# Transformer layer with mixed attention heads and a gated convolutional feed-forward block

A Trainium2 kernel in Tile, and a series of changes to it. Each change is traced through the code, then its result is given.

The kernel writes its instructions from Python generator tasks that a `Clock` with a cost model interleaves between the matmuls, under `tc.manual_schedule()`, so the order of the calls is the order on each engine's queue. Every weight product is three fp32r matmuls on high and low parts, which ScalarE and VectorE split from weights that are streamed through a few `wr` and `ld` slots. While the last attention heads run and after them, `project_ab` stores partial sums in `xab_dram`; then `xp` is closed, and `tx`, `tp` and `tr` take the right side of SBUF. `projected` reloads those sums, adds the last part of the projection, and builds the `TH`/`TL` operands through the `xb` and `sm` tiles for seven products per feed-forward unit. Tile adds the semaphores and slot waits, while flags in `ready` keep the calls in an order that the few slots can serve.

## The inputs

The reference program's inputs, by name, type and shape:

~~~text
x: float32 [1, 512, 2048]
attn_norm: float32 [1, 2048]
w_in: float32 [1, 2048, 5376]
a_q_gain: float32 [1, 64]
a_k_gain: float32 [1, 64]
a_sinks: float32 [1, 8]
c_q_gain: float32 [1, 64]
c_k_gain: float32 [1, 64]
rel_bias_table: float32 [32, 24]
mix_out_gain: float32 [1, 2048]
w_out: float32 [1, 2048, 2048]
ffn_norm: float32 [1, 2048]
w_up: float32 [1, 2048, 11264]
conv_w: float32 [1, 3, 11264]
conv_b: float32 [1, 11264]
w_down: float32 [1, 5632, 2048]
~~~

## The kernel

This version passes the check below. Parts that the changes do not touch are left out, as marked.

~~~python
import heapq
from contextlib import ExitStack
import numpy as np
import concourse.bass as bass
import concourse.tile as tile
from concourse import mybir
F32 = mybir.dt.float32
F32R = mybir.dt.float32r
AF = mybir.ActivationFunctionType
ALU = mybir.AluOpType
PSUM = bass.MemoryType.PSUM
DRAM = bass.MemoryType.DRAM
S = 512
HS = S // 2
D = 2048
KT = D // 128
NFF = 44
EPS = 1e-6
NEG = -1e30
SM_AG, SM_FG, SM_MG, SM_G4, SM_SINK, SM_CONV, SM_N = 0, 16, 32, 48, 52, 60, 60 + 88 * 4
C_ID, C_ONE, C_MASK, C_TRI = 0, 128, 256, 384
NB = 640
PAD = 152
GAP = (8, 10, 10)
MARGIN = 0.08
ORDER = "ACACACACCCCC"
MIX_ORDER = list(range(4, 8)) + list(range(4)) + list(range(8, 16))
class Engine:
    def __init__(self, clock, engine, cost):
        self.clock, self.engine, self.cost = clock, engine, cost
        self.free = 0.0
    def __getattr__(self, name):
        issue = getattr(self.engine, name)
        def timed(out, *args, **kwargs):
            res = issue(out, *args, **kwargs)
            n = int(np.prod(out.shape[1:]))
            self.free = max(self.free, self.clock.now()) + self.cost(name, n, args)
            self.clock.end = max(self.clock.end, self.free)
            return res
        return timed
def _pe_cost(name, n, args):
    if name == "transpose":
        return 0.09
    if args[0].dtype == F32:
        return 0.01 + 4 * n / 2400
    return (0.004 + n / 2400) if n >= 256 else 0.21
def _act_cost(name, n, args):
    return 0.22 + n / 1200
def _dve_cost(name, n, args):
    if name == "reciprocal":
        return 0.2 + n / 120
    return 0.2 + n / (1900 if name in ("tensor_scalar", "tensor_copy") else 960)
def _pool_cost(name, n, args):
    return 0.2 + n / 480
class Clock:
    def __init__(self):
        self.end = 0.0
        self.dma = 0.0
        self.count = 0
        self.queue = []
    def now(self):
        return self.pe.free
    def spawn(self, task):
        heapq.heappush(self.queue, (self.now(), self.count, task))
        self.count += 1
    def run(self):
        while self.queue and self.queue[0][0] <= self.now():
            task = heapq.heappop(self.queue)[2]
            self.end = 0.0
            try:
                wait = next(task)
            except StopIteration:
                continue
            wake = self.now() + wait if wait else max(self.end + MARGIN, self.now() + 0.01)
            heapq.heappush(self.queue, (wake, self.count, task))
            self.count += 1
    def idle(self):
        self.pe.free = max(self.pe.free, self.queue[0][0]) + 0.01
        self.run()
    def drain(self):
        while self.queue:
            self.idle()
def program(tc, xT, w_in, w_out, w_up, w_down, small, table, consts, onehot, lognum, out):
# ... lines 84 to 90 left out
    def load(dst, src):
        nc.sync.dma_start(dst, src)
        clock.dma = max(clock.dma, clock.now()) + int(np.prod(dst.shape)) * 4 / 250e3
        clock.end = max(clock.end, clock.dma + 2.2)
        return clock.dma + 2.2
    def together(tasks):
        left = [len(tasks)]
        def part(task):
            yield from task
            left[0] -= 1
        for task in tasks:
            spawn(part(task))
        while left[0]:
            yield 0.1
    with ExitStack() as ctx:
        cp = ctx.enter_context(tc.tile_pool(name="cp", bufs=1))
        wp = ctx.enter_context(tc.tile_pool(name="wp", bufs=2))
        ep = ctx.enter_context(tc.tile_pool(name="ep", bufs=1, side="right"))
        xctx = ctx.enter_context(ExitStack())
        xp = xctx.enter_context(tc.tile_pool(name="xp", bufs=1, side="right"))
        ps = ctx.enter_context(tc.tile_pool(name="ps", bufs=1, space=PSUM))
        dp = ctx.enter_context(tc.tile_pool(name="dp", bufs=1, space=DRAM))
        ctx.enter_context(tc.manual_schedule())
        o_dram = dp.tile([KT, 128, S], F32, name="o_dram")
        mix_dram = dp.tile([8, 2, 128, S], F32, name="mix_dram")
        xab_dram = dp.tile([KT, 128, S], F32, name="xab_dram")
        xm_dram = dp.tile([KT, 128, S], F32, name="xm_dram")
        g_dram = dp.tile([NFF, 128, S], F32, name="g_dram")
        rb = dp.tile([24, NB], F32, name="rb")
        sm = cp.tile([128, SM_CONV], F32, name="sm")
        cst = cp.tile([128, C_TRI], F32, name="cst")
        ident = cst[:, C_ID:C_ID + 128]
        ones = cst[:, C_ONE:C_ONE + 128]
        trir = cp.tile([128, 128], F32R, name="trir")
        r1 = cp.tile([128, S], F32, name="r1")
        few = cp.tile([128, 6], F32, name="few")
        epsc, onec, gp = few[:, :1], few[:, 1:2], few[:, 2:]
        pad = cp.tile([128, PAD], F32, name="pad")
        gacc = [cp.tile([128, S], F32, name="gacc", bufs=2) for _ in range(2)]
        gacc.append(gacc[1])
        total = {"pj": 2, "s": 4, "po": 1, "c": 1, "qs": 3, "st": 9, "akv": 4, "vt": 2, "av": 1, "strip": 2,
                 "sc": 3, "pt": 6, "sq": 6, "o": 2, "mx": 3, "dn": 3, "nm": 3, "es": 2,
                 "tq": 3, "acc": 1}
        shapes = {"sc": [128, 1280], "pt": [128, 1664], "vt": [128, 4, 2, 2, 64], "av": [128, 4, 2, 2, 64],
                  "mx": [128, 4], "dn": [128, 4], "nm": [128, 4], "es": [128, 4]}
        free = {tag: list(range(n)) for tag, n in total.items()}
        held = {}
        waiting = {tag: [] for tag in total}
        def grab(pool, tag, n=1, dtype=F32):
            tiles = []
            for x in range(n):
                i = free[tag].pop(0)
                kind = dtype[x] if isinstance(dtype, list) else dtype
                t = pool.tile(shapes.get(tag, [128, S]), kind, name=f"{tag}{i}", bufs=1)
                held[id(t)] = tag, i, t
                tiles.append(t)
            return tiles if n > 1 else tiles[0]
        def take(pool, tag, n=1, dtype=F32):
            me = object()
            waiting[tag].append(me)
            while len(free[tag]) < n or waiting[tag][0] is not me:
                yield 0.1
            waiting[tag].pop(0)
            return grab(pool, tag, n, dtype)
        def back(slots, wait):
            yield wait
            for tag, i, _ in slots:
                free[tag].append(i)
        def give(*tiles):
            slots = [held.pop(id(t)) for t in tiles]
            spawn(back(slots, max(clock.end - clock.now(), 0.01)))
        b_units = [(10 + p, 6 + p, 14 + p) for p in range(4)]
        c_units = [(26 + p, 18 + p, 34 + p) for p in range(8)]
# ... lines 164 to 169 left out
        stream += [w_in[2 * t + i] for i in range(2) for t in tiles_in[-2:]]
        stream += [w_out[2 * m] for m in range(KT)] + [w_out[2 * m + 1] for m in range(KT)]
        stream += ["a11", "p"]
        at = {"load": 0, "split": 0, "use": 0}
        got, raws, parts = {}, {}, {}
        ready = {}
        def load_next():
            i = at["load"]
            if i < len(stream):
                if isinstance(stream[i], str):
                    arrival = fetch(0, stream[i])
                    raws[i] = got[0, stream[i]], arrival
                else:
                    piece = wp.tile([128, stream[i].shape[1]], F32, name="wr", bufs=3)
                    raws[i] = piece, load(piece, stream[i])
                at["load"] = i + 1
        def split_next():
            i = at["split"]
            if i // 2 < len(stream):
                at["split"] = i + 1
                piece, arrival = raws[i // 2]
                n = piece.shape[1] // 2
                spawn(split(piece[:, i % 2 * n:i % 2 * n + n], arrival, i))
        def split(piece, arrival, key):
            hi = wp.tile([128, piece.shape[1]], F32R, name="wh", bufs=4)
            lo = wp.tile([128, piece.shape[1]], F32R, name="wl", bufs=4)
            if arrival > clock.now():
                yield arrival - clock.now()
            scalar.copy(hi, piece)
            yield
            vector.tensor_sub(lo, piece, hi.bitcast(F32))
            parts[key] = hi, lo
            if key in range(1, 2 * len(stream), 2):
                load_next()
        def mm3(pt, hi, lo, k, act, first, last):
            c = slice(k * 128, (k + 1) * 128)
            tensor.matmul(pt, hi[:, c], act[0], start=first, stop=False)
            tensor.matmul(pt, hi[:, c], act[1], start=False, stop=False)
            tensor.matmul(pt, lo[:, c], act[0], start=False, stop=last)
        def begin():
            while not free["pj"]:
                idle()
            return grab(ps, "pj")
        def accumulate(pt, acts, ks, each=None, first=True, last=True):
            half = min(len(acts), 8) // 2
            for k in ks:
                while acts[k] not in ready:
                    idle()
                if k % half == 0:
                    while at["use"] not in parts:
                        idle()
                    hi, lo = parts.pop(at["use"])
                    at["use"] += 1
                    split_next()
                mm3(pt, hi, lo, k % half, ready[acts[k]], first and k == 0, last and k == len(acts) - 1)
                if each:
                    each(k)
                clock.run()
        def product(acts, after):
            pt = begin()
            accumulate(pt, acts, range(len(acts)))
            spawn(after(pt))
            clock.run()
        rows = ["sq"]
        def rstd(pool, ss, n):
            y, a = yield from take(pool, rows[0], 2)
            scalar.activation(y, ss, AF.Ln, bias=epsc, scale=1.0 / n)
            scalar.activation(y, y, AF.Exp, scale=-0.5)
            yield
            gpsimd.tensor_mul(a, y, y)
            yield
            vector.scalar_tensor_tensor(a, ss, n * EPS, a, op0=ALU.add, op1=ALU.mult)
            give(ss)
            vector.scalar_tensor_tensor(a, a, -3.0 * n, y, op0=ALU.add, op1=ALU.mult)
            give(y)
            return a
        def row_rstd(pool, acc, n, r, minus=None):
            ss = yield from take(ps, "c")
            tensor.matmul(ss, ones, acc, start=True, stop=True)
            yield
            a = yield from rstd(pool, ss, n)
            vector.tensor_scalar(r, a, -1.0 / (2 * n), None, op0=ALU.mult)
            if minus is not None:
                vector.tensor_scalar(minus, a, 1.0 / (2 * n), None, op0=ALU.mult)
            give(a)
        def sumsq(pool, acc, t, first):
            if first:
                scalar.activation(acc, t, AF.Square)
                return
            sq = yield from take(pool, rows[0])
            scalar.activation(sq, t, AF.Square)
            yield
            gpsimd.tensor_add(acc, acc, sq)
            give(sq)
        def pair(pool, tag, bufs):
            return [pool.tile([128, S], F32R, name=tag, bufs=bufs) for _ in range(2)]
        def scaled_split(t, gain, hi, lo):
            scalar.activation(hi, t, AF.Copy, scale=gain)
            vector.scalar_tensor_tensor(lo, t, gain, hi.bitcast(F32), op0=ALU.mult, op1=ALU.subtract)
            return hi, lo
        nc.scalar.preload_act_table_set("natural_log_exp_and_others")
        vector.memset(pad, 0.0)
        vector.memset(ep.tile([128, 120], F32, name="end"), 0.0)
        vector.memset(epsc, EPS)
        vector.memset(onec, 1.0)
        with ExitStack() as actx:
            ap = actx.enter_context(tc.tile_pool(name="ap", bufs=1))
            restr = ap.tile([128, 128], F32R, name="restr")
            bdr = ap.tile([128, 128], F32R, name="bdr")
            def strips():
                for head in strip_order:
                    g = yield from take(ap, "strip")
                    a = rb[head:head + 1, 0:1]
                    load(g, bass.AP(tensor=a.tensor, offset=a.offset, ap=[[1, 128], [1, S]]))
                    yield
                    ready["strip", head] = g
            strip_order = []
            def backwards(t):
                a = t[:, S - 1:S]
                return bass.AP(tensor=a.tensor, offset=a.offset, ap=[a.ap[0], [-1, S]])
            HALF = (slice(0, 64), slice(64, 128))
            def stacked(q, key):
                res = yield from take(ap, "st", 2, F32R)
                for h in range(2):
                    scalar.copy(res[h][HALF[h]], q[HALF[h]])
                yield
                for h in range(2):
                    vector.tensor_sub(res[h][HALF[1 - h]], q[HALF[h]], res[h][HALF[h]].bitcast(F32))
                give(q)
                yield
                ready[key] = res
# ... lines 301 to 317 left out
            def normed(gain, rev, shape, key):
                def task(pt):
                    while "r1" not in ready:
                        yield 0.1
                    q = yield from take(ap, "qs")
# ... lines 323 to 333 left out
                    ss = yield from take(ps, "c")
                    tensor.matmul(ss, bdr, hi, start=True, stop=False)
                    tensor.matmul(ss, bdr, lo, start=False, stop=True)
                    give(hi, lo)
                    yield
# ... lines 339 to 344 left out
            def scaled(scale, shape, key):
                def task(pt):
                    while "r1" not in ready:
                        yield 0.1
                    q = yield from take(ap, "qs")
                    vector.scalar_tensor_tensor(q, pt, scale, r1, op0=ALU.mult, op1=ALU.mult)
                    give(pt)
                    yield
                    yield from shape(q, key)
                return task
# ... lines 355 to 377 left out
            def head_out(po, h, o):
                a, b = HALF[h], HALF[1 - h]
                t = yield from take(ap, "sq")
                scalar.copy(t[a], po[b])
                yield
                vector.tensor_add(o[a], po[a], t[a])
                give(t, po)
            def softmax_head(q, dup, vt, h, o, head, sinks, window):
# ... lines 386 to 400 left out
                def logits(i, off, n):
                    pt = yield from take(ps, "s")
                    w = max(n, 256)
                    c0 = min(128 * (3 - i), 256)
                    qb = q[:, i * 128:(i + 1) * 128]
                    tensor.matmul(pt[:, :w], qb, hh[:, c0:c0 + w], start=True, stop=False)
                    tensor.matmul(pt[:, :w], qb, ll[:, c0:c0 + w], start=False, stop=True)
                    vector.tensor_tensor_reduce(sc[:, off:off + n], pt[:, w - n:w], st[:, :n], 1.0, -3e38,
                                                   ALU.add, ALU.max, mx[:, i:i + 1])
                    give(pt)
                    yield
# ... lines 412 to 436 left out
                gpsimd.memset(pl[:, pad].bitcast(F32), 0.0)
                def place(t, i, n):
                    if window:
                        base, step = ((0, 128), (128, 128), (384, 128), (640, 256))[i]
                    else:
                        base, step = 128 * i, 384
                    b = t[:, base:base + 1]
                    return bass.AP(tensor=b.tensor, offset=b.offset, ap=[b.ap[0], [step, n // 128], [1, 128]])
# ... lines 445 to 474 left out
            BLK = [(0, 0, 512, 0), (1, 128, 384, 512), (2, 256, 256, 896), (3, 384, 128, 1152)]
            WIDE = [(0, 512, 0), (128, 384, 512), (256, 256, 896), (256, 256, 1408)]
# ... lines 477 to 558 left out
            left = {0: 4, 1: 4, 2: 8}
            def run_head(need, make, h, m, g, first):
                if h == 0:
                    outs[m] = yield from take(ap, "o")
# ... lines 563 to 581 left out
            def starter():
                while heads:
                    if running["n"] < 3 and clock.now() - running["last"] >= GAP[heads[0][4]] and \
                            all(k in ready for k in heads[0][0]):
                        running["n"] += 1
                        running["last"] = clock.now()
                        spawn(run_head(*heads.pop(0)))
                    yield 0.3
            def soft(head, sinks, window):
                def make(q, dup, vt, h, o):
                    return softmax_head(q[h], dup[h], vt, h, o, head, sinks, window)
                return make
            def stick(q, k, vt, h, o):
                return stick_head(q[h], k[h], vt, h, o)
# ... lines 596 to 630 left out
            def load_first(k):
                xs[k] = ap.tile([128, S], F32, name=f"st{k % 9}", bufs=1)
                load(xs[k], xT[k])
                if k == 0:
                    load(sm, small[:, :SM_CONV])
                if k % 2 == 0:
                    raw = wp.tile([128, 768], F32, name="wr", bufs=3)
                    for i, t in enumerate(b_units[0]):
                        c = k % 8 * 128
                        arrival = load(raw[:, 256 * i:256 * i + 256], w_in[2 * t + k // 8][:, c:c + 256])
                    fw[k] = raw, arrival
            def split_first(k):
                if k % 2 == 0:
                    for c in (0, 384):
                        spawn(split(fw[k][0][:, c:c + 384], fw[k][1], ("first", k, c)))
                    clock.run()
                ready[xg[k]] = scaled_split(xs[k], sm[:, SM_AG + k:SM_AG + k + 1], *pair(xp, "x", 32))
# ... lines 648 to 651 left out
            for c in (0, 384):
                hi = wp.tile([128, 384], F32R, name="wh", bufs=4)
                lo = wp.tile([128, 384], F32R, name="wl", bufs=4)
# ... lines 655 to 683 left out
            def bias_vectors():
# ... lines 685 to 687 left out
                tb = ap.tile([32, 24], F32, name="tb")
# ... lines 689 to 702 left out
            def matrices():
                sq = yield from take(ap, "sq")
                tri = sq[:, :384]
                load(tri, consts[:, C_TRI:C_TRI + 384])
                yield
                scalar.copy(trir, tri[:, :128])
                scalar.copy(bdr, tri[:, 128:256])
                scalar.copy(restr, tri[:, 256:])
                give(sq)
                for c in range(4):
                    vector.tensor_scalar(gp[:, c:c + 1], sm[:, SM_G4 + c:SM_G4 + c + 1],
                                            -1.0 / 128 * (0.125 if c % 2 == 0 else 1.0), None, op0=ALU.mult)
            def start():
                while any(t.gi_frame for t in squares):
                    yield 0.1
                yield from row_rstd(ap, acc, D, r1)
                give(acc)
                ready["r1"] = r1
                spawn(scaled(1.0, stacked, ("bk", 0))(first[0]))
                yield
                spawn(scaled(0.125, doubled, ("bq", 0))(first[1]))
                yield
                spawn(values(False, ("bv", 0))(first[2]))
                yield from bias_vectors()
            spawn(start())
            spawn(matrices())
            for p in range(1, 4):
                product(xg, scaled(1.0, stacked, ("bk", p)))
                product(xg, scaled(0.125, doubled, ("bq", p)))
                product(xg, values(False, ("bv", p)))
            product(xg, normed(1, True, doubled, ("ak", 0)))
            product(xg, values(True, ("av", 0)))
            spilled = []
            def last_products(q_after, v_after):
                q, v = begin(), begin()
                accumulate(q, xg, range(8))
                accumulate(v, xg, range(8), mix_load)
                accumulate(q, xg, range(8, 16))
                spawn(q_after(q))
                accumulate(v, xg, range(8, 16))
                spawn(v_after(v))
                clock.run()
            def mix_load(k):
                spawn(reload(k, [xp.tile([128, S], F32R, name="x", bufs=32) for x in range(2)]))
            def reload(i, parts):
                while MIX_ORDER[i] not in spilled:
                    yield 0.1
                for x in range(2):
                    load(parts[x].bitcast(F32), mix_dram[i, x])
                ready["mix", MIX_ORDER[i]] = parts
            for i, (group, p) in enumerate(units):
                if group == "C":
                    product(xg, normed(3, True, doubled, ("ck", p)))
                    q_after, v_after = normed(2, False, stacked, ("cq", p)), values(True, ("cv", p))
                    if i < len(units) - 1:
                        product(xg, q_after)
# ... lines 759 to 764 left out
            def project_ab(m):
                if m + 3 < KT:
                    residual(m + 3)
                product([("mix", i) for i in MIX_ORDER[:8]], add_to(m))
            def residual(m):
                t = xp.tile([128, S], F32, name="x", bufs=32)
                load(t, xT[m])
                xn.append(t)
            def add_to(m):
                def task(pt):
                    vector.tensor_add(xn[m], pt, xn[m])
                    give(pt)
                    yield
                    load(xab_dram[m], xn[m])
                    ready["xab", m] = True
                return task
            for m in range(3):
                residual(m)
            m = 0
            while left[2]:
                if m < KT:
                    project_ab(m)
                    m += 1
                else:
                    idle()
        rows[0] = "tq"
        mctx = ctx.enter_context(ExitStack())
        mp = mctx.enter_context(tc.tile_pool(name="mp", bufs=1, reuse_waits="tile"))
        rg, acc, r2, nr2 = r1, gacc[0], gacc[2], r1
        with ExitStack() as sctx:
            sp = sctx.enter_context(tc.tile_pool(name="sp", bufs=1, reuse_waits="tile"))
            def group_rstd():
                yield from row_rstd(sp, gacc[2], D // 2, rg)
                ready["rg"] = rg
            def mix_split(m):
                t = sp.tile([128, S], F32, name="ms", bufs=8)
                load(t, o_dram[m])
                yield
                ready["mix", m] = scaled_split(t, sm[:, SM_MG + m:SM_MG + m + 1], *pair(mp, "mc", 16))
            for i in MIX_ORDER[8:]:
                spawn(mix_split(i))
            spawn(group_rstd())
            while m < KT:
                project_ab(m)
                m += 1
            while ("rg" not in ready or any(("mix", i) not in ready for i in MIX_ORDER[8:])
                   or any(("xab", i) not in ready for i in range(KT))):
                idle()
            clock.run()
        xctx.close()
        tctx = ctx.enter_context(ExitStack())
        tx = ctx.enter_context(tc.tile_pool(name="tx", bufs=1, side="right", reuse_waits="tile"))
        tp = tctx.enter_context(tc.tile_pool(name="tp", bufs=1, side="right", reuse_waits="tile"))
        tr = tctx.enter_context(tc.tile_pool(name="tr", bufs=1, side="right", reuse_waits="tile"))
        cv = tx.tile([128, SM_N - SM_CONV + 32], F32, name="conv")
        TH = [tp.tile([128, 7 * HS], F32R, name=f"th{j}") for j in range(8)]
        TL = [tp.tile([128, 7 * HS], F32R, name=f"tl{j}") for j in range(8)]
        load(cv[:, :SM_N - SM_CONV], small[:, SM_CONV:])
        xs2, xb, quarters = [], [], {}
        def reload_x(m):
            t = tx.tile([128, S], F32, name="xn", bufs=4)
            load(t, xab_dram[m])
            xs2.append(t)
        def low(j, t, a, b):
            vector.tensor_sub(TL[j][:, a * HS:b * HS], t, TH[j][:, a * HS:b * HS].bitcast(F32))
        def even_forms(j):
            a = xb[2 * j]
            while j > 1 and ("odd", j - 2) not in ready:
                yield 0.1
            f = quarters[j] = tr.tile([128, 4 * HS], F32, name="sm", bufs=2)
            scalar.copy(TH[j][:, :HS], a[:, :HS])
            vector.tensor_sub(f[:, :HS], a[:, :HS], a[:, HS:])
            yield
            scalar.copy(TH[j][:, 3 * HS:4 * HS], f[:, :HS])
            low(j, a[:, :HS], 0, 1)
            yield
            low(j, f[:, :HS], 3, 4)
            ready["even", j] = True
        def odd_forms(j):
            while j not in quarters:
                yield 0.1
            a, b, f = xb[2 * j], xb[2 * j + 1], quarters[j]
            q = [f[:, i * HS:(i + 1) * HS] for i in range(4)]
            vector.scalar_tensor_tensor(q[2], b[:, HS:], -1.0, q[0], op0=ALU.mult, op1=ALU.subtract)
            yield
            scalar.copy(TH[j][:, 5 * HS:6 * HS], q[2])
            scalar.copy(TH[j][:, HS:3 * HS], b)
            vector.tensor_sub(q[1], b[:, HS:], a[:, HS:])
            vector.scalar_tensor_tensor(q[3], q[2], -1.0, b[:, :HS], op0=ALU.mult, op1=ALU.subtract)
            low(j, q[2], 5, 6)
            yield
            scalar.copy(TH[j][:, 4 * HS:5 * HS], q[1])
            scalar.copy(TH[j][:, 6 * HS:], q[3])
            low(j, b, 1, 3)
            yield
            low(j, q[1], 4, 5)
            low(j, q[3], 6, 7)
            ready["odd", j] = True
        def projected(m):
            def task(pt):
                t = xs2[m]
                sq = yield from take(tx, "tq")
                vector.tensor_mul(sq, pt, rg)
                give(pt)
                vector.tensor_add(t, sq, t)
                give(sq)
                yield
                while m > 2 and ("odd", (m - 3) // 2) not in ready:
                    yield 0.1
                b = tx.tile([128, S], F32, name="xb", bufs=3)
                xb.append(b)
                scalar.activation(b, t, AF.Copy, scale=sm[:, SM_FG + m:SM_FG + m + 1])
                done = scalar.free
                load(xm_dram[m], t)
                if m + 3 < KT:
                    reload_x(m + 3)
                yield max(done - clock.now(), 0.01)
                yield from (odd_forms if m % 2 else even_forms)(m // 2)
                yield from sumsq(tx, acc, t, m == 0)
                if m == KT - 1:
                    yield
                    yield from row_rstd(tx, acc, D, r2, nr2)
                    ready["r2"] = True
            return task
        STEPS = [("a11", 0, "y"), ("p", 3, "z"), ("q", 5, "y"), ("a12", 1, "x"), ("v", 4, "y"), ("r", 2, "z"),
                 ("a22", 6, "y")]
        ops, nload = {}, [0]
        def place():
            nload[0] += 1
            if (nload[0] - 1) // 3 % 2 == 0:
                return tr.tile([128, 1024], F32, name="ld", bufs=3)
            return wp.tile([128, 1024], F32, name="wr", bufs=3)
        def fetch(u, name):
            if u > NFF or u == NFF and name not in DOWN:
                return
            t = got[u, name] = place()
            if u == NFF:
                return load(t, w_down[0][DOWN.index(name)])
            first, second = {"a11": ((0, 0), None), "a12": ((0, 1), None), "a22": ((1, 1), None),
                             "p": ((1, 0), (1, 1)), "v": ((0, 0), (1, 0))}[name]
            arrival = load(t, w_up[u, first[0], first[1]])
            if second:
                nc.gpsimd.dma_start(t, w_up[u, second[0], second[1]], accum_op=ALU.add)
                arrival += 4
            return arrival
        def add_raw(u, name, a, b):
            if u < NFF:
                first = u == 0 and name == "q"
                t = got[u, name] = place() if first else tr.tile([128, 1024], F32, name="sm", bufs=2)
                vector.tensor_add(t, got[u, a], got[u, b])
        DOWN = ["a11", "p", "a12"]
        def source(s):
            u, j = divmod(s, 7)
            if u < NFF:
                return got[u, STEPS[j][0]]
            return got[u, DOWN[j]] if s < 7 * NFF + 3 else None
        def cast(s):
            if source(s) is not None:
                hi = wq.tile([128, 1024], F32R, name="hi", bufs=4)
                lo = wq.tile([128, 1024], F32R, name="lo", bufs=4)
                ops[s] = [(hi, lo)]
                scalar.copy(hi, source(s))
        def rest(s):
            if source(s) is not None:
                hi, lo = ops[s][0]
                vector.tensor_sub(lo, source(s), hi.bitcast(F32))
        def first_sum():
            while len(raws) < len(stream):
                yield 0.1
            yield max(raws[len(stream) - 1][1] - clock.now(), 0.01)
            fetch(0, "a12")
            add_raw(0, "q", "p", "a11")
        for i in range(3):
            reload_x(i)
        spawn(first_sum())
        for i in range(KT):
            product([("mix", x) for x in MIX_ORDER[8:]], projected(i))
        mctx.close()
        wq = ctx.enter_context(tc.tile_pool(name="wq", bufs=1, reuse_waits="tile"))
        while (0, "q") not in got:
            idle()
        def second():
            cast(2)
            yield
            rest(2)
        spawn(second())
        fetch(0, "v")
        fetch(0, "a22")
        post = {}
        def row(u, kind):
            tag = "wh" if kind in ("sg", "ug", "cg") else "wl"
            t = post[u, kind] = wp.tile([128, S], F32, name=tag, bufs=4)
            return t
        def w(t, i):
            return cv[:, 4 * t + i:4 * t + i + 1]
        def taps(c, x, t):
            vector.scalar_tensor_tensor(c[:, 1:], x[:, :S - 1], w(t, 1), c[:, 1:], op0=ALU.mult, op1=ALU.add)
            vector.scalar_tensor_tensor(c[:, 2:], x[:, :S - 2], w(t, 0), c[:, 2:], op0=ALU.mult, op1=ALU.add)
        psy, psz = {}, {}
        A, B = slice(0, HS), slice(HS, S)
        def after(s):
            u, j = divmod(s, 7)
            v = u - 1
            if u < NFF and j == 1:
                scalar.copy(row(u, "sg")[:, A], psy[u][:, A])
            if u < NFF and j == 2:
                scalar.copy(row(u, "cd")[:, B], psz[u][:, B])
            if u < NFF and j == 3:
                scalar.copy(post[u, "sg"][:, B], psy[u][:, A])
            if u < NFF and j == 5:
                scalar.copy(post[u, "cd"][:, A], psy[u][:, A])
            if s == 2:
                add_raw(u, "r", "q", "a12")
            cast(s + 3)
            rest(s + 3)
            if j == 5:
                add_raw(u + 1, "q", "p", "a11")
            if j == 1 and u:
                add_raw(u, "r", "q", "a12")
            if u < NFF and j == 6:
                t = row(u, "ug")
                vector.tensor_add(t, psz[u], post[u, "sg"])
# ... lines 987 to 1006 left out
        def operands(s):
            if s < 2:
                ops[s] = []
                for _ in range(2):
                    while at["use"] not in parts:
                        idle()
                    ops[s].append(parts.pop(at["use"]))
                    at["use"] += 1
                    split_next()
            return ops.pop(s)
        GS = {}
        def gates(f):
            hi, lo = GS[f]
            load(lo.bitcast(F32), g_dram[f])
            yield
            scalar.copy(hi, lo.bitcast(F32))
            yield
            vector.tensor_sub(lo, lo.bitcast(F32), hi.bitcast(F32))
            ready["g", f] = hi, lo
        for s in range(7 * NFF):
            u, j = divmod(s, 7)
            if j == 0:
                psy[u] = ps.tile([128, S], F32, name=f"s{u % 2}", bufs=1)
                psz[u] = ps.tile([128, S], F32, name=f"s{2 + u % 2}", bufs=1)
                for name in ("a11", "p", "a12") if u else ("a11", "p"):
                    fetch(u + 1, name)
            if j == 3 and u + 1 < NFF:
                for name in ("v", "a22") if u else ("a12", "v", "a22"):
                    fetch(u + 1, name)
            while s == 2 and ("odd", 7) not in ready or s == 6 and "r2" not in ready:
                idle()
            after(s)
            if u == NFF - 3 and j < 5:
                names = [f"tq{i}" if i < 3 else "xb" if i < 6 else "xn" for i in (2 * j, 2 * j + 1)]
                GS[j] = [tx.tile([128, S], F32R, name=x, bufs={"xn": 4, "xb": 3}.get(x, 1)) for x in names]
                spawn(gates(j))
            name, form, chain = STEPS[j]
            to = {"y": psy[u][:, A], "x": psz[u][:, A], "z": psz[u][:, B]}[chain]
            pieces = operands(s)
            per = 8 // len(pieces)
            for k in range(8):
                while ("even" if form in (0, 3) else "odd", k) not in ready:
                    idle()
                hi, lo = pieces[k // per]
                c, t = slice(k % per * 128, (k % per + 1) * 128), slice(form * HS, (form + 1) * HS)
                tensor.matmul(to, hi[:, c], TH[k][:, t], start=j < 2 and k == 0, stop=False, skip_group_check=True)
                tensor.matmul(to, hi[:, c], TL[k][:, t], start=False, stop=False, skip_group_check=True)
                tensor.matmul(to, lo[:, c], TH[k][:, t], start=False, stop=k == 7, skip_group_check=True)
                if s < 3:
                    clock.run()
            clock.run()
        tctx.close()
        gq = ctx.enter_context(tc.tile_pool(name="gq", bufs=1, reuse_waits="tile"))
        wide = 6
        stream += [w_down[c][m][:, :chunks[c][1] * 128] for c in range(len(chunks)) for m in range(wide) if c or m > 2]
        stream += [w_down[c][m][:, :chunks[c][1] * 128] for m in range(wide, KT) for c in range(len(chunks))]
        for x in range(3):
            load_next()
        def summed(m):
            def task(pt):
                t = gq.tile([128, S], F32, name="xo", bufs=3)
                load(t, xm_dram[m])
                yield
                vector.tensor_add(t, pt, t)
                if id(pt) in held:
                    give(pt)
                yield
                load(out[m], t)
            return task
        sums = [ps.tile([128, S], F32, name=x, bufs=1) for x in ("s0", "s2", "po0", "c0", "s1", "s3")]
        for f in range(5, NFF - 8):
            GS[f] = [gq.tile([128, S], F32R, name=f"g{x}_{f}") for x in range(2)]
# ... lines 1079 to 1081 left out
        def first_part(m, ks):
            hi, lo = ops[7 * NFF + m][0]
            for k in ks:
                while ("g", k) not in ready:
                    idle()
                mm3(sums[m], hi, lo, k, ready["g", k], k == 0, False)
                clock.run()
# ... lines 1089 to 1100 left out
        for i, f in enumerate(range(NFF - 8, NFF)):
            t = wq.tile([128, 1024], F32R, name="hi" if i < 4 else "lo", bufs=4)
            GS[f] = [t[:, :S], t[:, S:]]
        for c, (c0, n) in enumerate(chunks):
            for m in range(wide):
                if c + 1 < len(chunks):
                    for f in range(chunks[c + 1][0], sum(chunks[c + 1])):
                        if f % 8 == m or m == 5 and f % 8 > 5:
                            spawn(gates(f))
                if c or m > 2:
                    accumulate(sums[m], [("g", f) for f in range(c0, c0 + n)], range(n), None, c == 0,
                               c == len(chunks) - 1)
# ... lines 1113 to 1142 left out
def _pieces(w):
    k, n = w.shape
    w = w.reshape(k // 1024, 8, 128, n // 128, 128).transpose(3, 0, 2, 1, 4)
    return np.ascontiguousarray(w).reshape(n // 128 * (k // 1024), 128, 1024)
def kernel(x, attn_norm, w_in, a_q_gain, a_k_gain, a_sinks, c_q_gain, c_k_gain, rel_bias_table,
# ... lines 1148 to 1157 left out
    def column(v):
        return np.asarray(v, f).reshape(-1, 128).T
    conv = np.concatenate([np.asarray(conv_w, f)[0], np.asarray(conv_b, f)], axis=0)
    conv = conv.reshape(4, 88, 128).transpose(2, 1, 0).reshape(128, 352)
    gains = np.stack([np.tile(np.asarray(g, f)[0], 2) for g in (a_q_gain, a_k_gain, c_q_gain, c_k_gain)], axis=1)
# ... lines 1163 to 1179 left out
    for name, a in arrays.items():
        a = np.ascontiguousarray(a)
        feeds[f"in_{name}_dram"] = a
        args.append(nc.dram_tensor(f"in_{name}_dram", a.shape, mybir.dt.from_np(a.dtype), kind="ExternalInput").ap())
    args.append(nc.dram_tensor("out_0_dram", (KT, 128, S), F32, kind="ExternalOutput").ap())
# ... lines 1185 to 1190 left out
~~~

## The check

Each version is built for the chip and then run in the instruction-level simulator with its race detector on. The run must end, and the outputs must be finite and agree with the reference within bounds. A version can fail by a data race (a PSUM bank conflict among them), a semaphore race, a deadlock, NaN or inf, wrong values, a read of memory that it has not written, or a refusal by the build. The simulator fills memory that was never written with NaN and refuses most reads of bytes that still belong to an earlier tile. Tile gives a tile its slot at its first write; tiles of one tag take their slots in the order in which the code first writes them, while other ready work may be reordered; a deadlock over slots is found when the kernel is built.

## Change 1, to the kernel above

~~~diff
--- before.py
+++ after.py
@@ -105,7 +105,6 @@
     with ExitStack() as ctx:
         cp = ctx.enter_context(tc.tile_pool(name="cp", bufs=1))
         wp = ctx.enter_context(tc.tile_pool(name="wp", bufs=2))
-        ep = ctx.enter_context(tc.tile_pool(name="ep", bufs=1, side="right"))
         xctx = ctx.enter_context(ExitStack())
         xp = xctx.enter_context(tc.tile_pool(name="xp", bufs=1, side="right"))
         ps = ctx.enter_context(tc.tile_pool(name="ps", bufs=1, space=PSUM))
@@ -269,7 +268,6 @@
             return hi, lo
         nc.scalar.preload_act_table_set("natural_log_exp_and_others")
         vector.memset(pad, 0.0)
-        vector.memset(ep.tile([128, 120], F32, name="end"), 0.0)
         vector.memset(epsc, EPS)
         vector.memset(onec, 1.0)
         with ExitStack() as actx:
@@ -816,10 +814,10 @@
         tx = ctx.enter_context(tc.tile_pool(name="tx", bufs=1, side="right", reuse_waits="tile"))
         tp = tctx.enter_context(tc.tile_pool(name="tp", bufs=1, side="right", reuse_waits="tile"))
         tr = tctx.enter_context(tc.tile_pool(name="tr", bufs=1, side="right", reuse_waits="tile"))
-        cv = tx.tile([128, SM_N - SM_CONV + 32], F32, name="conv")
+        cv = tx.tile([128, SM_N - SM_CONV], F32, name="conv")
         TH = [tp.tile([128, 7 * HS], F32R, name=f"th{j}") for j in range(8)]
         TL = [tp.tile([128, 7 * HS], F32R, name=f"tl{j}") for j in range(8)]
-        load(cv[:, :SM_N - SM_CONV], small[:, SM_CONV:])
+        load(cv, small[:, SM_CONV:])
         xs2, xb, quarters = [], [], {}
         def reload_x(m):
             t = tx.tile([128, S], F32, name="xn", bufs=4)
@@ -909,8 +907,7 @@
             return arrival
         def add_raw(u, name, a, b):
             if u < NFF:
-                first = u == 0 and name == "q"
-                t = got[u, name] = place() if first else tr.tile([128, 1024], F32, name="sm", bufs=2)
+                t = got[u, name] = tr.tile([128, 1024], F32, name="sm", bufs=2)
                 vector.tensor_add(t, got[u, a], got[u, b])
         DOWN = ["a11", "p", "a12"]
         def source(s):
~~~

The change removes the `ep` pool and its `end` tile, trims `conv` by 32 columns, and gives the first `q` sum an `sm` tile in place of one from `place()`. Two things are to be checked: whether the `sm` slots serve both `q` and the `quarters` tiles in first-write order without a circular wait, and whether every later `place()` tile gets a slot its earlier readers can release.

`sm` has two slots. `p`, the stream's last entry, is loaded several pieces ahead, so `first_sum` writes `q` near product 14, before `even_forms(7)`. The last reader of `q` is `add_raw(u, "r", "q", "a12")` at `s == 2`, behind the wait for `("odd", 7)`. `q` therefore keeps one slot, and `quarters[7]` can only take that of `quarters[6]`.

`projected(13)` and `projected(14)` both wait for `("odd", 5)`, so no flag puts `odd_forms(6)` before `even_forms(7)`. `odd_forms(6)` issues its last reads after three yields, and `Clock` charges the vector engine 10.8 µs per two products against 10.4 µs of matmuls. Those reads land behind the `tensor_sub` that first writes `quarters[7]`. The Trainium skill's PSUM page calls this queue strict FIFO: the write waits for `quarters[6]`, whose readers stand behind the write. Both slots are held and the circle is closed.

`a12` of unit 1 is the eighth `place()` call, an `ld` tile. The three `ld` tiles (`p` and `a12` of unit 0, `p` of unit 1) have readers on that stopped queue, so this fetch waits too.

Verdict: it deadlocks.

Result: the version deadlocked.

~~~text
DeadlockException: Deadlock detected!
Tile sm_8285 (needed by I-8287, InstTensorTensor from kernel.py::35) is waiting for a slot of tag 'sm' (without tag= or offset=, a tile's tag is its name) of pool 'tr' (bufs=2); all of that tag's slots are held by sm_8145, sm_8198.
Tile ld_8401 (needed by I-8402, InstDMACopy from kernel.py::92) is waiting for a slot of tag 'ld' (without tag= or offset=, a tile's tag is its name) of pool 'tr' (bufs=3); all of that tag's slots are held by ld_8112, ld_8196, ld_8261.
If the tiles on a line above must be live at the same time, raise bufs= for their tag or give some of them another tag.
  line 1182, in kernel: with tile.TileContext(nc) as tc:
~~~

## Change 2, to the kernel above

~~~diff
--- before.py
+++ after.py
@@ -105,7 +105,6 @@
     with ExitStack() as ctx:
         cp = ctx.enter_context(tc.tile_pool(name="cp", bufs=1))
         wp = ctx.enter_context(tc.tile_pool(name="wp", bufs=2))
-        ep = ctx.enter_context(tc.tile_pool(name="ep", bufs=1, side="right"))
         xctx = ctx.enter_context(ExitStack())
         xp = xctx.enter_context(tc.tile_pool(name="xp", bufs=1, side="right"))
         ps = ctx.enter_context(tc.tile_pool(name="ps", bufs=1, space=PSUM))
@@ -269,7 +268,6 @@
             return hi, lo
         nc.scalar.preload_act_table_set("natural_log_exp_and_others")
         vector.memset(pad, 0.0)
-        vector.memset(ep.tile([128, 120], F32, name="end"), 0.0)
         vector.memset(epsc, EPS)
         vector.memset(onec, 1.0)
         with ExitStack() as actx:
@@ -807,8 +805,7 @@
             while m < KT:
                 project_ab(m)
                 m += 1
-            while ("rg" not in ready or any(("mix", i) not in ready for i in MIX_ORDER[8:])
-                   or any(("xab", i) not in ready for i in range(KT))):
+            while "rg" not in ready or any(("mix", i) not in ready for i in MIX_ORDER[8:]):
                 idle()
             clock.run()
         xctx.close()
@@ -816,10 +813,10 @@
         tx = ctx.enter_context(tc.tile_pool(name="tx", bufs=1, side="right", reuse_waits="tile"))
         tp = tctx.enter_context(tc.tile_pool(name="tp", bufs=1, side="right", reuse_waits="tile"))
         tr = tctx.enter_context(tc.tile_pool(name="tr", bufs=1, side="right", reuse_waits="tile"))
-        cv = tx.tile([128, SM_N - SM_CONV + 32], F32, name="conv")
+        cv = tx.tile([128, SM_N - SM_CONV], F32, name="conv")
         TH = [tp.tile([128, 7 * HS], F32R, name=f"th{j}") for j in range(8)]
         TL = [tp.tile([128, 7 * HS], F32R, name=f"tl{j}") for j in range(8)]
-        load(cv[:, :SM_N - SM_CONV], small[:, SM_CONV:])
+        load(cv, small[:, SM_CONV:])
         xs2, xb, quarters = [], [], {}
         def reload_x(m):
             t = tx.tile([128, S], F32, name="xn", bufs=4)
@@ -829,8 +826,6 @@
             vector.tensor_sub(TL[j][:, a * HS:b * HS], t, TH[j][:, a * HS:b * HS].bitcast(F32))
         def even_forms(j):
             a = xb[2 * j]
-            while j > 1 and ("odd", j - 2) not in ready:
-                yield 0.1
             f = quarters[j] = tr.tile([128, 4 * HS], F32, name="sm", bufs=2)
             scalar.copy(TH[j][:, :HS], a[:, :HS])
             vector.tensor_sub(f[:, :HS], a[:, :HS], a[:, HS:])
~~~

The change drops the `ep` pool and its tile, trims `conv`, and removes the wait on `("xab", i)` before `xctx.close()` and the wait at the head of `even_forms`. Two things are to be checked: whether every `add_to` task has issued its store from `xn[m]` before `xctx.close()`, and whether `odd_forms(j - 2)` has issued its last read of `quarters[j - 2]` before `even_forms(j)` writes its `sm` tile.

`clock.run()` after the last `project_ab` product takes `add_to(15)` to its `yield`: the `tensor_add` is issued, and the task sleeps at least 0.2 + 512/960 + 0.08 = 0.81 µs before `load(xab_dram[m], xn[m])`. The remaining loop tests only `rg` and the `mix` pairs, whose tasks were spawned before `while m < KT`, and the closing `clock.run()` does not advance `now()`. `xctx.close()` runs with the store of `xn[15]` unissued.

`tx` and `tp` take over the bytes of `xp`. The `cv` and `reload_x` loads enter `nc.sync` first, the store later. A `tx` load on the bytes of `xn[15]` waits for the store's read, and the store stands behind it: the Trainium skill's DMA page puts such waits on the issuing sequencer. The `tq` tile of `projected(0)` is in `tx` too and meets the same wait where it covers those bytes, so its `tensor_mul` never reads `pt`. `give` has already returned the `pj` number, and product 2's first matmul waits for that tag's single slot.

The loop removed from `even_forms` tested j - 2. `projected(2j)` still waits for `("odd", (2j - 3) // 2)`, the same flag, so this place holds.

Verdict: it deadlocks.

Result: the version deadlocked.

~~~text
DeadlockException: Deadlock detected!
Tile pj1_7510 (needed by I-7511, InstMatmult from kernel.py::35) is waiting for a slot of tag 'pj1' (without tag= or offset=, a tile's tag is its name) of pool 'ps' (bufs=1); all of that tag's slots are held by pj1_7421.
If the tiles on a line above must be live at the same time, raise bufs= for their tag or give some of them another tag.
  line 1180, in kernel: with tile.TileContext(nc) as tc:
~~~

## Change 3, to the kernel above

This one passes the check and is taken as given; later changes start from it.

~~~diff
--- before.py
+++ after.py
@@ -269,7 +269,6 @@
             return hi, lo
         nc.scalar.preload_act_table_set("natural_log_exp_and_others")
         vector.memset(pad, 0.0)
-        vector.memset(ep.tile([128, 120], F32, name="end"), 0.0)
         vector.memset(epsc, EPS)
         vector.memset(onec, 1.0)
         with ExitStack() as actx:
@@ -816,10 +815,10 @@
         tx = ctx.enter_context(tc.tile_pool(name="tx", bufs=1, side="right", reuse_waits="tile"))
         tp = tctx.enter_context(tc.tile_pool(name="tp", bufs=1, side="right", reuse_waits="tile"))
         tr = tctx.enter_context(tc.tile_pool(name="tr", bufs=1, side="right", reuse_waits="tile"))
-        cv = tx.tile([128, SM_N - SM_CONV + 32], F32, name="conv")
+        cv = tx.tile([128, SM_N - SM_CONV], F32, name="conv")
         TH = [tp.tile([128, 7 * HS], F32R, name=f"th{j}") for j in range(8)]
         TL = [tp.tile([128, 7 * HS], F32R, name=f"tl{j}") for j in range(8)]
-        load(cv[:, :SM_N - SM_CONV], small[:, SM_CONV:])
+        load(cv, small[:, SM_CONV:])
         xs2, xb, quarters = [], [], {}
         def reload_x(m):
             t = tx.tile([128, S], F32, name="xn", bufs=4)
~~~

## Change 4, on top of change 3

~~~diff
--- before.py
+++ after.py
@@ -105,7 +105,6 @@
     with ExitStack() as ctx:
         cp = ctx.enter_context(tc.tile_pool(name="cp", bufs=1))
         wp = ctx.enter_context(tc.tile_pool(name="wp", bufs=2))
-        ep = ctx.enter_context(tc.tile_pool(name="ep", bufs=1, side="right"))
         xctx = ctx.enter_context(ExitStack())
         xp = xctx.enter_context(tc.tile_pool(name="xp", bufs=1, side="right"))
         ps = ctx.enter_context(tc.tile_pool(name="ps", bufs=1, space=PSUM))
@@ -775,7 +774,6 @@
                     give(pt)
                     yield
                     load(xab_dram[m], xn[m])
-                    ready["xab", m] = True
                 return task
             for m in range(3):
                 residual(m)
@@ -806,8 +804,7 @@
             while m < KT:
                 project_ab(m)
                 m += 1
-            while ("rg" not in ready or any(("mix", i) not in ready for i in MIX_ORDER[8:])
-                   or any(("xab", i) not in ready for i in range(KT))):
+            while "rg" not in ready or any(("mix", i) not in ready for i in MIX_ORDER[8:]):
                 idle()
             clock.run()
         xctx.close()
@@ -828,8 +825,6 @@
             vector.tensor_sub(TL[j][:, a * HS:b * HS], t, TH[j][:, a * HS:b * HS].bitcast(F32))
         def even_forms(j):
             a = xb[2 * j]
-            while j > 1 and ("odd", j - 2) not in ready:
-                yield 0.1
             f = quarters[j] = tr.tile([128, 4 * HS], F32, name="sm", bufs=2)
             scalar.copy(TH[j][:, :HS], a[:, :HS])
             vector.tensor_sub(f[:, :HS], a[:, :HS], a[:, HS:])
@@ -840,8 +835,6 @@
             low(j, f[:, :HS], 3, 4)
             ready["even", j] = True
         def odd_forms(j):
-            while j not in quarters:
-                yield 0.1
             a, b, f = xb[2 * j], xb[2 * j + 1], quarters[j]
             q = [f[:, i * HS:(i + 1) * HS] for i in range(4)]
             vector.scalar_tensor_tensor(q[2], b[:, HS:], -1.0, q[0], op0=ALU.mult, op1=ALU.subtract)
@@ -868,18 +861,18 @@
                 vector.tensor_add(t, sq, t)
                 give(sq)
                 yield
-                while m > 2 and ("odd", (m - 3) // 2) not in ready:
-                    yield 0.1
                 b = tx.tile([128, S], F32, name="xb", bufs=3)
                 xb.append(b)
                 scalar.activation(b, t, AF.Copy, scale=sm[:, SM_FG + m:SM_FG + m + 1])
-                done = scalar.free
                 load(xm_dram[m], t)
+                if m < KT - 2:
+                    yield from sumsq(tx, acc, t, m == 0)
                 if m + 3 < KT:
                     reload_x(m + 3)
-                yield max(done - clock.now(), 0.01)
+                yield
                 yield from (odd_forms if m % 2 else even_forms)(m // 2)
-                yield from sumsq(tx, acc, t, m == 0)
+                if m >= KT - 2:
+                    yield from sumsq(tx, acc, t, m == 0)
                 if m == KT - 1:
                     yield
                     yield from row_rstd(tx, acc, D, r2, nr2)
@@ -908,8 +901,7 @@
             return arrival
         def add_raw(u, name, a, b):
             if u < NFF:
-                first = u == 0 and name == "q"
-                t = got[u, name] = place() if first else tr.tile([128, 1024], F32, name="sm", bufs=2)
+                t = got[u, name] = tr.tile([128, 1024], F32, name="sm", bufs=2)
                 vector.tensor_add(t, got[u, a], got[u, b])
         DOWN = ["a11", "p", "a12"]
         def source(s):
@@ -931,13 +923,14 @@
             while len(raws) < len(stream):
                 yield 0.1
             yield max(raws[len(stream) - 1][1] - clock.now(), 0.01)
-            fetch(0, "a12")
             add_raw(0, "q", "p", "a11")
         for i in range(3):
             reload_x(i)
         spawn(first_sum())
         for i in range(KT):
             product([("mix", x) for x in MIX_ORDER[8:]], projected(i))
+            if i == KT - 2:
+                fetch(0, "a12")
         mctx.close()
         wq = ctx.enter_context(tc.tile_pool(name="wq", bufs=1, reuse_waits="tile"))
         while (0, "q") not in got:
@@ -1027,10 +1020,10 @@
             if j == 0:
                 psy[u] = ps.tile([128, S], F32, name=f"s{u % 2}", bufs=1)
                 psz[u] = ps.tile([128, S], F32, name=f"s{2 + u % 2}", bufs=1)
-                for name in ("a11", "p", "a12") if u else ("a11", "p"):
+                for name in ("a11", "p", "a12"):
                     fetch(u + 1, name)
             if j == 3 and u + 1 < NFF:
-                for name in ("v", "a22") if u else ("a12", "v", "a22"):
+                for name in ("v", "a22"):
                     fetch(u + 1, name)
             while s == 2 and ("odd", 7) not in ready or s == 6 and "r2" not in ready:
                 idle()
~~~

The change removes `ep`, the `xab` flags and the waits in `even_forms`, `odd_forms` and `projected`, reorders `sumsq`, puts `q` in `sm`, and fetches `a12` at fixed points. Two things are to be checked: whether every first write of an `xb` or `sm` tile follows all reads of the tile whose slot it takes, and whether every store to `xab_dram` is issued before `xctx.close()`.

`xb` has three slots and `sm` two. The waits on `("odd", ...)` before the `xb` tile and in `even_forms` are gone, and `sumsq` now precedes most forms, so no flag orders a first write after the reads of the tile it replaces. `q` also pins an `sm` slot until `r` at `s == 2`. This can be a second fault, but the earliest reuses are by `xb[3]` and `quarters[2]`, after products 4 and 5 in the count from one.

`add_to(15)` issues its `tensor_add` and sleeps at least 0.81 µs at its `yield`; `load(xab_dram[m], xn[m])` follows that. The loop before `xctx.close()` tests only `rg` and the `mix` pairs, spawned before the last products, so `xp` closes with the store unissued.

The `cv` and `reload_x` loads into `tx` then enter `nc.sync` ahead of the store. A load on the bytes of `xn[15]` waits for the store's read, and the store stands behind the load. `projected(0)` writes its `tq` tile in `tx` as well, under the same wait where it covers those bytes, so its `tensor_mul` never releases `pt`. Its `pj` tag has one slot, and the third product's first matmul waits for it.

Verdict: it deadlocks.

Result: the version deadlocked.

~~~text
DeadlockException: Deadlock detected!
Tile pj1_7504 (needed by I-7505, InstMatmult from kernel.py::35) is waiting for a slot of tag 'pj1' (without tag= or offset=, a tile's tag is its name) of pool 'ps' (bufs=1); all of that tag's slots are held by pj1_7421.
If the tiles on a line above must be live at the same time, raise bufs= for their tag or give some of them another tag.
  line 1177, in kernel: with tile.TileContext(nc) as tc:
~~~

## Change 5, on top of change 3

~~~diff
--- before.py
+++ after.py
@@ -105,7 +105,6 @@
     with ExitStack() as ctx:
         cp = ctx.enter_context(tc.tile_pool(name="cp", bufs=1))
         wp = ctx.enter_context(tc.tile_pool(name="wp", bufs=2))
-        ep = ctx.enter_context(tc.tile_pool(name="ep", bufs=1, side="right"))
         xctx = ctx.enter_context(ExitStack())
         xp = xctx.enter_context(tc.tile_pool(name="xp", bufs=1, side="right"))
         ps = ctx.enter_context(tc.tile_pool(name="ps", bufs=1, space=PSUM))
@@ -828,8 +827,6 @@
             vector.tensor_sub(TL[j][:, a * HS:b * HS], t, TH[j][:, a * HS:b * HS].bitcast(F32))
         def even_forms(j):
             a = xb[2 * j]
-            while j > 1 and ("odd", j - 2) not in ready:
-                yield 0.1
             f = quarters[j] = tr.tile([128, 4 * HS], F32, name="sm", bufs=2)
             scalar.copy(TH[j][:, :HS], a[:, :HS])
             vector.tensor_sub(f[:, :HS], a[:, :HS], a[:, HS:])
@@ -840,8 +837,6 @@
             low(j, f[:, :HS], 3, 4)
             ready["even", j] = True
         def odd_forms(j):
-            while j not in quarters:
-                yield 0.1
             a, b, f = xb[2 * j], xb[2 * j + 1], quarters[j]
             q = [f[:, i * HS:(i + 1) * HS] for i in range(4)]
             vector.scalar_tensor_tensor(q[2], b[:, HS:], -1.0, q[0], op0=ALU.mult, op1=ALU.subtract)
@@ -908,8 +903,7 @@
             return arrival
         def add_raw(u, name, a, b):
             if u < NFF:
-                first = u == 0 and name == "q"
-                t = got[u, name] = place() if first else tr.tile([128, 1024], F32, name="sm", bufs=2)
+                t = got[u, name] = tr.tile([128, 1024], F32, name="sm", bufs=2)
                 vector.tensor_add(t, got[u, a], got[u, b])
         DOWN = ["a11", "p", "a12"]
         def source(s):
@@ -931,13 +925,14 @@
             while len(raws) < len(stream):
                 yield 0.1
             yield max(raws[len(stream) - 1][1] - clock.now(), 0.01)
-            fetch(0, "a12")
             add_raw(0, "q", "p", "a11")
         for i in range(3):
             reload_x(i)
         spawn(first_sum())
         for i in range(KT):
             product([("mix", x) for x in MIX_ORDER[8:]], projected(i))
+            if i == KT - 2:
+                fetch(0, "a12")
         mctx.close()
         wq = ctx.enter_context(tc.tile_pool(name="wq", bufs=1, reuse_waits="tile"))
         while (0, "q") not in got:
@@ -1027,10 +1022,10 @@
             if j == 0:
                 psy[u] = ps.tile([128, S], F32, name=f"s{u % 2}", bufs=1)
                 psz[u] = ps.tile([128, S], F32, name=f"s{2 + u % 2}", bufs=1)
-                for name in ("a11", "p", "a12") if u else ("a11", "p"):
+                for name in ("a11", "p", "a12"):
                     fetch(u + 1, name)
             if j == 3 and u + 1 < NFF:
-                for name in ("v", "a22") if u else ("a12", "v", "a22"):
+                for name in ("v", "a22"):
                     fetch(u + 1, name)
             while s == 2 and ("odd", 7) not in ready or s == 6 and "r2" not in ready:
                 idle()
~~~

The change removes the `ep` pool and the waits in `even_forms` and `odd_forms`, puts the first `q` sum in `sm`, and moves the `a12` fetches for the first two units. Two things are to be checked: whether the fetches through `place()` reach `ld` and `wr` slots whose readers are already issued, and whether `q` and the `quarters` tiles share the two `sm` slots without a circular wait.

Calls of `place()` run in threes. `a11`, `p` and `a12` of unit 0 take `ld`; `v` and `a22` of unit 0 and `a11` of unit 1 take `wr`; `p` and `a12` of unit 1 are calls seven and eight, `ld` again. Call eight, now at `j == 0`, needs the slot of `p` of unit 0, which the `split` copies and subtractions and the `q` sum read. The subtractions and the sum are vector instructions, and the fetch waits on `nc.sync`, so it holds up no reader itself. It ends only if the vector queue advances.

`q` is written in `sm` before `even_forms(7)`, and its last reader is the `r` sum at `s == 2`, after `("odd", 7)`. One slot is left, so `quarters[7]` needs that of `quarters[6]`. `projected(13)` and `projected(14)` both wait for `("odd", 5)`, and `odd_forms(6)` has three yields on a vector engine charged 10.8 µs per 10.4 µs of matmuls. Its last reads are issued behind the `tensor_sub` that first writes `quarters[7]`. In the FIFO vector queue that write waits for reads behind it: both `sm` slots stay held, and the `a12` fetch waits with them.

Verdict: it deadlocks.

Result: the version deadlocked.

~~~text
DeadlockException: Deadlock detected!
Tile ld_8264 (needed by I-8265, InstDMACopy from kernel.py::92) is waiting for a slot of tag 'ld' (without tag= or offset=, a tile's tag is its name) of pool 'tr' (bufs=3); all of that tag's slots are held by ld_8112, ld_8204, ld_8261.
Tile sm_8287 (needed by I-8289, InstTensorTensor from kernel.py::35) is waiting for a slot of tag 'sm' (without tag= or offset=, a tile's tag is its name) of pool 'tr' (bufs=2); all of that tag's slots are held by sm_8145, sm_8196.
If the tiles on a line above must be live at the same time, raise bufs= for their tag or give some of them another tag.
  line 1179, in kernel: with tile.TileContext(nc) as tc:
~~~

## Change 6, on top of change 3

~~~diff
--- before.py
+++ after.py
@@ -105,7 +105,6 @@
     with ExitStack() as ctx:
         cp = ctx.enter_context(tc.tile_pool(name="cp", bufs=1))
         wp = ctx.enter_context(tc.tile_pool(name="wp", bufs=2))
-        ep = ctx.enter_context(tc.tile_pool(name="ep", bufs=1, side="right"))
         xctx = ctx.enter_context(ExitStack())
         xp = xctx.enter_context(tc.tile_pool(name="xp", bufs=1, side="right"))
         ps = ctx.enter_context(tc.tile_pool(name="ps", bufs=1, space=PSUM))
@@ -840,8 +839,6 @@
             low(j, f[:, :HS], 3, 4)
             ready["even", j] = True
         def odd_forms(j):
-            while j not in quarters:
-                yield 0.1
             a, b, f = xb[2 * j], xb[2 * j + 1], quarters[j]
             q = [f[:, i * HS:(i + 1) * HS] for i in range(4)]
             vector.scalar_tensor_tensor(q[2], b[:, HS:], -1.0, q[0], op0=ALU.mult, op1=ALU.subtract)
~~~

The change removes the empty `ep` pool and the loop in which `odd_forms` waits for `j` to appear in `quarters`. Two things are to be checked: whether `even_forms(j)` has stored `quarters[j]` and issued the write of its first quarter before `odd_forms(j)` looks it up, and whether `xp`, `tx`, `tp` and `tr` are placed correctly on the right side without `ep`.

`projected(2j)` waits, from j = 2 on, for odd flag (2j - 3) // 2 = j - 2, and `projected(2j + 1)`, from j = 1 on, for j - 1. `odd_forms(j - 1)` starts after flag j - 2 and has three yields, so flag j - 1 comes more than one 0.1 µs poll later. Ungated tasks are a 24-matmul product apart, and `take` serves in order. `xb[2j]` is thus written before `xb[2j + 1]`.

Each task then sleeps until `done`, the scalar engine's `free`. Two activations there end at least 0.22 + 512/1200 = 0.65 µs apart, and `Clock` pops the earlier wake first. The loop in `even_forms(j)` tests j - 2 again and falls through, so it stores `quarters[j]` and issues the `tensor_sub` into `f[:, :HS]` before its first `yield`. `odd_forms(j)` finds the tile, and its read of `q[0]` follows that write.

In the version it starts from, `ep` holds no tile and occupies zero bytes. Without it `xp` starts at the same place, and `tx`, `tp` and `tr` follow `xctx.close()` in the same order, at the same addresses.

Verdict: it passes the check.

Result: the version passed the check.
